# A change to a kernel

A Trainium2 kernel in raw Bass. Each change is traced through the code before it is run; then its result is given, and at the end why.

## The inputs

From the reference program:

~~~python
D_MODEL = 1024
BATCH = 1
SEQ = 512
DEPTH = 1
DEC_BATCH = 8
DEC_SEQ = 1
PAST_LEN = 2048
PAGE_SIZE = 128
EPS = 1e-6
POOL_WINDOWS = (2, 4, 8, 16)
N_POOL_GROUPS = len(POOL_WINDOWS)
D_POOL = D_MODEL
POOL_GROUP = D_POOL // N_POOL_GROUPS
POOL_HIST = max(POOL_WINDOWS) - 1
ATT_GROUPS = ((128, 1), (512, 4), (2048, 16))
N_ATT_GROUPS = len(ATT_GROUPS)
N_SLOTS = 8
HEAD_DIM = 64
N_HEADS = N_ATT_GROUPS * N_SLOTS
D_ATT = N_HEADS * HEAD_DIM
D_ATT_OUT = N_SLOTS * HEAD_DIM
D_FF = 2816
CONV_W = 3
D_IN = D_POOL + 3 * D_ATT + 2 * D_MODEL
IN_SPLITS = (D_POOL, D_POOL + D_ATT, D_POOL + 2 * D_ATT, D_POOL + 3 * D_ATT, D_POOL + 3 * D_ATT + D_MODEL)
kernel_name = 'hybrid_pool_dilated_attn_convffn_step'
_drawn_inputs = setup_inputs
def setup_inputs(seed: int = 0) -> dict:
    key = jax.random.key(seed)
    ks = jax.random.split(key, 28)
    f32 = jnp.float32
    def nrm(k, shape, s=1.0):
        return jax.random.normal(k, shape, f32) * s
    def gain(k):
        return 1.0 + nrm(k, (DEPTH, D_MODEL), 0.05)
    L = [min(win, PAST_LEN) for win, _ in ATT_GROUPS]
    return {
        'x_prompt': nrm(ks[0], (BATCH, SEQ, D_MODEL)),
        'x_sample': nrm(ks[1], (DEC_BATCH, DEC_SEQ, D_MODEL)),
        'c_prompt': nrm(ks[2], (BATCH, D_MODEL)),
        'c_sample': nrm(ks[3], (DEC_BATCH, D_MODEL)),
        'cache_k_w128': nrm(ks[4], (DEPTH, DEC_BATCH, L[0], N_SLOTS, HEAD_DIM)),
        'cache_v_w128': nrm(ks[5], (DEPTH, DEC_BATCH, L[0], N_SLOTS, HEAD_DIM)),
        'cache_k_w512': nrm(ks[6], (DEPTH, DEC_BATCH, L[1], N_SLOTS, HEAD_DIM)),
        'cache_v_w512': nrm(ks[7], (DEPTH, DEC_BATCH, L[1], N_SLOTS, HEAD_DIM)),
        'cache_k_w2048': nrm(ks[8], (DEPTH, DEC_BATCH, L[2], N_SLOTS, HEAD_DIM)),
        'cache_v_w2048': nrm(ks[9], (DEPTH, DEC_BATCH, L[2], N_SLOTS, HEAD_DIM)),
        'state_pool': nrm(ks[10], (DEPTH, DEC_BATCH, POOL_HIST, D_POOL)),
        'state_conv': nrm(ks[11], (DEPTH, DEC_BATCH, CONV_W - 1, 2 * D_FF)),
        'w_ada': nrm(ks[12], (DEPTH, D_MODEL, 6 * D_MODEL), 0.5 * D_MODEL ** -0.5),
        'b_ada': nrm(ks[13], (DEPTH, 6 * D_MODEL), 0.01),
        'g_pre_mix': gain(ks[14]),
        'g_post_mix': gain(ks[15]),
        'g_pre_ffn': gain(ks[16]),
        'g_post_ffn': gain(ks[17]),
        'w_in': nrm(ks[18], (DEPTH, D_MODEL, D_IN), D_MODEL ** -0.5),
        'w_pool_map': nrm(ks[19], (DEPTH, N_POOL_GROUPS, POOL_GROUP, POOL_GROUP), POOL_GROUP ** -0.5),
        'pool_scale': 1.0 + nrm(ks[20], (DEPTH, D_POOL), 0.1),
        'w_proj_pool': nrm(ks[21], (DEPTH, D_POOL, D_MODEL), D_POOL ** -0.5),
        'w_proj_att': nrm(ks[22], (DEPTH, D_ATT_OUT, D_MODEL), D_ATT_OUT ** -0.5),
        'w_out': nrm(ks[23], (DEPTH, D_MODEL, D_MODEL), D_MODEL ** -0.5),
        'w_up': nrm(ks[24], (DEPTH, D_MODEL, 2 * D_FF), D_MODEL ** -0.5),
        'w_conv': nrm(ks[25], (DEPTH, CONV_W, 2 * D_FF), CONV_W ** -0.5),
        'b_conv': nrm(ks[26], (DEPTH, 2 * D_FF), 0.01),
        'w_down': nrm(ks[27], (DEPTH, D_FF, D_MODEL), D_FF ** -0.5),
    }
def setup_inputs(seed=0):
    import zlib
    import numpy as np
    out = dict(_drawn_inputs(seed))
    spreads = {}
    factors = {'b_ada': 3.604, 'g_post_mix': 4.027, 'g_post_ffn': 4.133, 'b_conv': 8.0}
    for name, (base, spread) in spreads.items():
        noise = np.random.default_rng([zlib.crc32(name.encode()), seed]).standard_normal(out[name].shape)
        drawn = base * np.exp(spread * noise) if base else spread * noise
        out[name] = jnp.asarray(drawn.astype(out[name].dtype))
    for name, factor in factors.items():
        out[name] = (out[name] * factor).astype(out[name].dtype)
    return out
~~~

## The kernel

This version passes the check below. Parts that the changes do not touch are left out, as marked.

~~~python
from contextlib import ExitStack
import concourse.bass as bass
from concourse import mybir
F32 = mybir.dt.float32
F32R = mybir.dt.float32r
BF16 = mybir.dt.bfloat16
ALU = mybir.AluOpType
ACT = mybir.ActivationFunctionType
AX_X = mybir.AxisListType.X
P = 128
D = 1024
KT = D // P
# ... lines 13 to 48 left out
SADA = 8
OADA = SADA + PAIRS
FIRST, MIDDLE = SADA // 2, OADA // 2
LATE = 12 - MIDDLE
UNITS = (
    [("pair", p, k) for p in range(PAIRS) for k in range(NU)] + [("map", m, 0) for m in range(2)] + [("pp", m, 0) for m in range(8)]
    + [("pa", m, 0) for m in range(4)] + [("out", m, 0) for m in range(8)] + [("up", i, h) for i in range(FT) for h in range(2)]
    + [("down", m, part) for m in range(8) for part in range(3)]
)
N = {u: n for n, u in enumerate(UNITS)}
MID = [("map", 0), ("map", 1)] + [("pp", q) for q in range(8)] + [("pa", q) for q in range(4)]
SUMS = (
    [("pair", p, k) for p in range(PAIRS) for k in range(NU) if (p, k) != (0, 2)] + [("map", i) for i in range(8)] + [("pp", i) for i in range(8)]
    + [("pa", i) for i in range(8)] + [("out", i) for i in range(8)] + [("up", i, h) for i in range(FT) for h in range(2)]
    + [("down", m) for m in range(8)]
)
SUM = {s: i for i, s in enumerate(SUMS)}
THIRD = ("pair", 0, 2)
PLACE = {0: 0, 1: 1, 2: 2, 3: 3}
for n in range(4, len(UNITS)):
    if UNITS[n] == ("up", 0, 1):
        PLACE[n] = 3
    elif UNITS[n] == ("out", 2, 0):
        PLACE[n] = 2
    elif UNITS[n] == ("down", 7, 2):
        PLACE[n] = 4
    elif UNITS[n][0] != "map":
        PLACE[n] = 1 - PLACE[max(m for m in PLACE if PLACE[m] < 2)]
LAST = {n: max(m for m in PLACE if m < n and PLACE[m] == PLACE[n]) for n in PLACE if any(PLACE[m] == PLACE[n] for m in PLACE if m < n)}
LAST_ROWS = [(0, slice(0, D)), (1, slice(0, D)), (2, slice(0, D)), (3, slice(0, D // 2)), (3, slice(D // 2, D))]
SPLITS = sorted(PLACE)
SPLIT = {n: i for i, n in enumerate(SPLITS)}
def tiles(x):
    return x.rearrange("(k p) n -> p k n", p=P)
def unit_cols(n):
    return 6 * P if UNITS[n][0] == "down" and UNITS[n][2] == 2 else UW
def program(nc, ins, outs):
    w_in, w_up, w_down = ins["w_in"][0], ins["w_up"][0], ins["w_down"][0]
    w_ada, w_out = ins["w_ada"][0], ins["w_out"][0]
    caches = [(ins[f"cache_k_w{w}"], ins[f"cache_v_w{w}"]) for w in WINS]
    scratch = nc.dram_tensor("sample_qkv", (3 * NG, NB, DA), F32, kind="Internal").ap()
    with ExitStack() as ctx:
        def sem(name):
            return ctx.enter_context(nc.semaphore(name))
        def psum(name, shape):
            return ctx.enter_context(nc.psum_tensor(name, shape, F32))
        top = [2048]
        def region(nbytes):
            at = top[0]
            top[0] = at + (nbytes + 31) // 32 * 32
            assert top[0] <= 229344, top[0]
            return at
        def put(name, shape, dt, at):
            return nc.alloc_sbuf_tensor_at(name, [P, *shape], dt, offset=at)
        def new(name, shape, dt=F32):
            n = 2 if dt == BF16 else 4
            for s in shape:
                n *= s
            return put(name, shape, dt, region(n))
# ... lines 108 to 110 left out
        ffn_rows = put("ffn_rows", [4, D], F32, r_act)
        ffnb = put("ffnb", [2, TC], F32, r_act + FULL)
        ys_rows = put("ys_rows", [D], F32, r_act + FULL + 2 * TC * 4)
        r_x = region(4 * D * 4 + KT * NB * 4)
        x_rows, xsT = put("x_rows", [4, D], F32, r_x), put("xsT", [KT, NB], F32, r_x + 4 * D * 4)
# ... lines 116 to 122 left out
        xs_rows = put("xs_rows", [D], F32, r_z + FULL)
        c_rows, c_tanh, c_silu = (put(n, [D], F32, r_z + FULL + 4096 * i) for i, n in ((1, "c_rows"), (2, "c_tanh"), (3, "c_silu")))
# ... lines 125 to 127 left out
        mix_rows = put("mix_rows", [4, D], F32, r_u)
# ... lines 129 to 135 left out
        hist_rows = put("hist_rows", [D], F32, r_ada + 2048)
# ... lines 137 to 152 left out
        r_last = r_act + FULL + 2 * TC * 4 + D * 4
# ... lines 154 to 157 left out
        S = new("S", [2, 2, 256])
# ... lines 159 to 164 left out
        x_sq = put("x_sq", [2, D], F32, r_s)
        sq, ssq = put("sq", [2, TC], F32, r_s), put("ssq", [TC], F32, r_s + 2 * TC * 4)
        mixb, un = put("mixb", [2, TC], F32, r_s + 3 * TC * 4), put("un", [4, TP], F32, r_s + 3 * TC * 4)
        x_new_sq = put("x_new_sq", [2, D], F32, r_s)
# ... lines 169 to 181 left out
        nrm, x_sum, xn_sum = new("nrm", [6, 4 + NB]), new("x_sum", [5]), new("xn_sum", [4])
        mixS, sSq, sSum = new("mixS", [KT, NB]), new("sSq", [KT, NB]), new("sSum", [NB])
# ... lines 184 to 189 left out
        small = new("small", [KT, NB])
# ... lines 191 to 208 left out
        tail_rows = put("tail_rows", [D], F32, r_pw)
# ... lines 210 to 242 left out
        def sum_in(s):
            return third if s == THIRD else accv[SUM[s] % 2]
        psX, psN = psT[:, 512:1024], [psS[:, 512:1024], psT[:, 0:512]]
        rs_s = nrm[:, 5, 4:].unsqueeze(1).to_broadcast([P, KT, NB])
# ... lines 247 to 256 left out
        raw_full = [sem(f"raw_full{i}") for i in range(RAW)]
        ada_in = [sem(f"ada_in{i}") for i in range(8)]
        kS_full = [sem(f"kS_full{i}") for i in range(4)]
        vS_full = sem("vS_full")
        ada_done, ada_rowed, folded, ada_out = sem("ada_done"), sem("ada_rowed"), sem("folded"), sem("ada_out")
        q_full, pr_zeroed, pv_done = [sem(f"q_full{i}") for i in range(4)], sem("pr_zeroed"), sem("pv_done")
        masks_ready, o_rowed = sem("masks_ready"), sem("o_rowed")
        hi_ready, lo_ready = sem("hi_ready"), sem("lo_ready")
        unit_done, part_done = sem("unit_done"), sem("part_done")
        acc_free = [sem("acc_free0"), sem("acc_free1")]
        c_loaded, vec_loaded, hist_loaded, conv_loaded = (
            sem(x) for x in ("c_loaded", "vec_loaded", "hist_loaded", "conv_loaded"))
        x_loaded, x_summed = [sem(f"x_loaded{t}") for t in range(4)], sem("x_summed")
        pool_k, pool_step, pooled = sem("pool_constants"), sem("pool_step"), sem("pooled")
        dve_step = sem("dve_step")
        c_tanhed, c_ready, silu_turned, silu_out, vec_turned, vec_out = (
            sem(x) for x in ("c_tanhed", "c_ready", "silu_turned", "silu_out", "vec_turned", "vec_out"))
        xs_loaded = sem("xs_loaded")
        x_turned, x_out, xs_turned, xs_out, hist_turned, hist_ready = (
            sem(x) for x in ("x_turned", "x_out", "xs_turned", "xs_out", "hist_turned", "hist_ready"))
        rs_out, third_free = sem("rs_out"), sem("third_free")
        squared, summed, mean_ready, std_ready, rooted, rs_ready = (
            sem(x) for x in ("squared", "summed", "mean_ready", "std_ready", "rooted", "rs_ready"))
        xr_ready, gained, us_ready = sem("xr_ready"), sem("gained"), sem("us_ready")
        u_ready, act_ready, act_split, x_upd = sem("u_ready"), sem("act_ready"), sem("act_split"), sem("x_upd")
        us_hid, mix_out, mix_turned, rows_out = sem("us_hid"), sem("mix_out"), sem("mix_turned"), sem("rows_out")
        x_new_summed, xs_new_summed, xn_dve, xn_act, xn_turned, xn_taken = (
            sem(x) for x in ("x_new_summed", "xs_new_summed", "xn_dve", "xn_act", "xn_turned", "xn_taken"))
        ys_upd, hsc_ready = sem("ys_upd"), sem("hsc_ready")
        v_turned, k_turned, v_nat, k_nat = sem("v_turned"), sem("k_turned"), sem("v_nat"), sem("k_nat")
        v_out, k_out = [sem(f"v_out{g}") for g in range(NG)], [sem(f"k_out{i}") for i in range(2)]
        scored, maxed, expd, turned, copied, valued, o_taken = (
            sem(x) for x in ("scored", "maxed", "expd", "turned", "copied", "valued", "o_taken"))
        stat_moved, gap_ready, wgt_ready, share_ready, share_spread, o_joined, o_hid, o_lod = (
            sem(x) for x in ("stat_moved", "gap_ready", "wgt_ready", "share_ready", "share_spread", "o_joined", "o_hid", "o_lod"))
        smpT_ready, rows_turned, smp_ready, smp_stored, smp_back, new_rows = (
            sem(x) for x in ("smpT_ready", "rows_turned", "smp_ready", "smp_stored", "smp_back", "new_rows"))
        tail_turned, tail_ready, tail_stored = sem("tail_turned"), sem("tail_ready"), sem("tail_stored")
        pooled_split, mixed_hid, merged, merged_split = sem("pooled_split"), sem("mixed_hid"), sem("merged"), sem("merged_split")
        prod_done, score_sum, smp_in, smp_max, smp_exp = sem("prod_done"), sem("score_sum"), sem("smp_in"), sem("smp_max"), sem("smp_exp")
        o_new_ready, smp_turned, pr_ready, smp_summed, os_hid, os_lod = (
            sem(x) for x in ("o_new_ready", "smp_turned", "pr_ready", "smp_summed", "os_hid", "os_lod"))
# ... lines 299 to 306 stand in the diff
            eng.wait_ge(unit_done, N[u] + 1)
        def evacuated(eng, s):
            if s == THIRD:
                eng.wait_ge(third_free, 1)
            else:
                eng.wait_ge(acc_free[SUM[s] % 2], SUM[s] // 2 + 1)
        @block.sync
        def _(sp):
            def unit(u, src):
                n = N[u]
                if n >= RAW and n - RAW in SPLIT:
                    sp.wait_ge(lo_ready, SPLIT[n - RAW] + 1)
                elif n >= RAW:
                    sp.wait_ge(unit_done, n - RAW + 1)
                sp.dma_start(raw[:, n % RAW, 0:unit_cols(n)].rearrange("p (k n) -> p k n", n=src.shape[-1]), src).then_inc(raw_full[n % RAW], 16)
            def block_of(w, at, cols=P):
                return tiles(w)[:, :, at:at + cols]
            def ada_load(s):
                if s == SADA - 2:
                    sp.wait_ge(c_ready, 1)
                    sp.wait_ge(xs_turned, 1)
                    sp.wait_ge(x_summed, 5)
                if s == SADA - 1:
                    sp.wait_ge(c_ready, 1)
                    sp.wait_ge(silu_turned, 1)
                if s == SADA:
# ... lines 333 to 378 left out
            for t in range(4):
                sp.dma_start(x_rows[:, t, :], ins["x_prompt"][0, t * P:(t + 1) * P]).then_inc(x_loaded[t], 16)
# ... lines 381 to 389 left out
            def pair_unit(n):
                _, p, k = UNITS[n]
                if k < 9:
                    g, part = divmod(k, 3)
                    at = p * P + (D + part * NG * DA + g * DA)
                elif k < 11:
                    at = p * 2 * P + (k - 9) * P
                else:
                    at = p * 2 * P + (D + 3 * NG * DA + (k - 11) // 2 * D + (k - 11) % 2 * P)
# ... lines 399 to 523 left out
                unit(("out", m, 0), block_of(w_out, m * P))
                if m == 1:
                    ada_load(OADA)
                    ada_load(OADA + 1)
                    sp.dma_start(conv_rows[0:2 * FT, :, :], ins["state_conv"][0].rearrange("b j (m c) -> m (b j) c", c=P)).then_inc(conv_loaded, 16)
                if 3 <= m < 6:
                    ada_load(OADA + 2 * m - 4)
                    ada_load(OADA + 2 * m - 3)
            for i in range(FT):
                for h in range(2):
                    unit(("up", i, h), block_of(w_up, i * P + h * FF))
                    if i >= 2:
                        copy(2, 2 * i + h + 36)
                    if (i, h) == (1, 1):
                        for s in range(OADA + 8, OADA + 12):
                            ada_load(s)
            for m in range(8):
                for part in range(3):
                    r0, r1 = 8 * part, min(8 * part + 8, FT)
                    unit(("down", m, part), tiles(w_down)[:, r0:r1, m * P:(m + 1) * P])
                    if m < 6 and (3 * m + part) % 2:
                        copy(2, 80 + (3 * m + part) // 2)
                    if m < 4 and part == 2:
                        copy(2, 36 + m)
            sp.wait_ge(hu_rowed, 2)
            for j in range(CONV_TAIL):
# ... lines 550 to 556 stand in the diff
                sp.wait_ge(ys_ready, i + 1)
                sp.dma_start(outs["y"][1].rearrange("b t n -> (b t) n")[:, c], ys_rows[0:NB, c]).then_inc(y_out, 16)
            sp.wait_ge(y_out, 16 * (len(LAST_ROWS) + 2))
            sp.wait_ge(rows_done, 16 * (2 + CONV_TAIL))
            sp.wait_ge(new_rows, 16 * 2 * NG)
            sp.wait_ge(tail_stored, 32)
            sp.wait_ge(copy_done, 16 * 2 * (89 + 16 + 4))
            for i in range(2):
                sp.wait_ge(k_out[i], 16 * PAIRS * NG // 2)
            for g in range(NG):
                sp.wait_ge(v_out[g], 16 * PAIRS)
        @block.gpsimd
        def _(pool):
            n = [0]
            def step(ins_):
                n[0] += 1
                ins_.then_inc(pool_step, 1)
                pool.wait_ge(pool_step, n[0])
            step(pool.memset(ident[:, :], 0.0))
            step(pool.memset(ones[:, :], 1.0))
            step(pool.memset(eps[:, :], EPS))
            pool.affine_select(out=ident[:, :], in_=ident[:, :], compare_op=ALU.not_equal, fill=1.0, base=0,
                               pattern=[[-1, P]], channel_multiplier=1).then_inc(pool_k, 1)
            step(pool.memset(mask[:, :, :], 0.0))
            step(pool.memset(pw[:, :, 0:16], 0.0))
            for t in range(16):
                step(pool.memset(inv_count[:, t:t + 1], 1.0 / (t + 1)))
            step(pool.affine_select(out=mask[:, 0, :], in_=mask[:, 0, :], compare_op=ALU.is_ge, fill=NEG, base=0, pattern=[[1, P]], channel_multiplier=-1))
            for i in range(1, 4):
# ... lines 586 to 588 left out
                else:
                    step(ins_)
            for gi in range(4):
                win = 2 ** (gi + 1)
                evacuated(pool, ("pair", gi, 9))
                evacuated(pool, ("pair", gi, 10))
                t0 = 2 * gi
                step(pool.tensor_copy(u_tail[:, t0:t0 + 2, :], uT[:, t0:t0 + 2, TP - POOL_HIST:TC]))
                for t in (t0, t0 + 1):
                    u = uT[:, t, 0:TP]
                    step(pool.tensor_copy(pw[:, 0, 16:17], uT[:, t, 0:1]))
                    step(pool.tensor_tensor(pw[:, 0, 17:16 + TP], uT[:, t, 1:TP], uT[:, t, 0:TP - 1], ALU.add))
                    b = 0
                    for lv in range(1, gi + 1):
                        sh = 2 ** lv
                        step(pool.tensor_tensor(pw[:, 1 - b, 16:16 + TP], pw[:, b, 16:16 + TP], pw[:, b, 16 - sh:16 + TP - sh], ALU.add))
                        b = 1 - b
                    head = win - 1
                    step(pool.tensor_tensor(pw[:, b, 16:16 + head], pw[:, b, 16:16 + head], inv_count[:, 0:head], ALU.mult))
                    step(pool.tensor_scalar(pw[:, b, 16 + head:16 + TP], pw[:, b, 16 + head:16 + TP], 1.0 / win, 0.0, ALU.mult, ALU.add))
                    step(pool.tensor_tensor(u, pw[:, b, 16:16 + TP], u, ALU.subtract))
                if gi == 0:
                    pool.wait_ge(hist_ready, 1)
                us = uT[:, t0:t0 + 2, TP:TC]
                tmp = pw[:, 0, 16:32].rearrange("p (a b) -> p a b", a=2)
                step(pool.tensor_tensor(tmp, us, hist_sum[:, t0:t0 + 2, :], ALU.add))
                step(pool.tensor_scalar(tmp, tmp, 1.0 / win, 0.0, ALU.mult, ALU.add))
                pool.tensor_tensor(us, tmp, us, ALU.subtract).then_inc(pooled, 1)
                if gi < 3:
                    pool.wait_ge(pooled, gi + 1)
            for i in range(6):
                pool.wait_ge(kS_full[i % 4], 16 * (i // 4 + 1))
                pool.wait_ge(q_full[i % 4], 16 * (i // 4 + 1))
                for b in range(4):
                    ins_ = pool.tensor_tensor(kS[i][:, b, :], kS[i][:, b, :], qS[i][:, b, :], ALU.mult)
                ins_.then_inc(prod_done, 1)
            pool.wait_ge(prod_done, 6)
            pool.memset(prT[:, :, :], 0.0).then_inc(pr_zeroed, 1)
            for i in range(8):
                evacuated(pool, ("pa", i))
                pool.tensor_tensor(tha[:, i, :], tha[:, i, :], thp[:, i, :], ALU.add).then_inc(merged, 1)
            pool.wait_ge(tail_stored, 32)
            for i in range(FT):
# ... lines 632 to 637 stand in the diff
                if n not in SPLIT:
                    return
                act.wait_ge(raw_full[n % RAW], 16 * (n // RAW + 1))
                if n in LAST:
                    act.wait_ge(unit_done, LAST[n] + 1)
                act.activation(w_hi[PLACE[n]][:, 0:unit_cols(n)], raw[:, n % RAW, 0:unit_cols(n)], ACT.Copy).then_inc(hi_ready, 1)
            def free(s):
                return acc_free[SUM[s] % 2]
            def of(s):
                return accv[SUM[s] % 2]
            act.wait_ge(c_loaded, 32)
            act.activation(c_tanh[0:MC, :], c_rows[0:MC, :], ACT.Tanh, scale=0.5).then_inc(c_tanhed, 1)
            act.wait_ge(silu_turned, 1)
            act.activation(siluT[:, 0:KT * MC].rearrange("p (k c) -> p k c", k=KT), acc[1][:, 0, 0:KT * MC].rearrange("p (k c) -> p k c", k=KT),
                           ACT.Copy, scale=0.5).then_inc(silu_out, 1)
            for i in range(8):
                t, k0 = i // 2, i % 2 * 4
                act.wait_ge(x_turned, i + 1)
                act.activation(xT[:, k0:k0 + 4, t * P:(t + 1) * P], psT[:, 512 * (i % 2):512 * (i % 2) + 512].rearrange("p (a b) -> p a b", a=4), ACT.Copy).then_inc(x_out, 1)
            act.wait_ge(xs_turned, 1)
            act.activation(xsT[:, :, :], acc[0][:, 1, 256:256 + KT * NB].rearrange("p (a b) -> p a b", a=KT), ACT.Copy).then_inc(xs_out, 1)
            act.wait_ge(vec_turned, 1)
            act.activation(vec[:, :], acc[1][:, 1, 0:3 * 88], ACT.Copy).then_inc(vec_out, 1)
            def root(n):
                c = slice(0, 5 if n == 1 else 4 + NB)
                act.wait_ge(mean_ready, n)
                act.activation(nrm[:, 1, c], nrm[:, 0, c], ACT.Sqrt).then_inc(std_ready, 1)
# ... lines 665 to 668 left out
            for k in range(KT):
# ... lines 670 to 672 left out
                act.activation(act_hi[:, k, 0:TP], uT[:, k, 0:TP], ACT.Identity, bias=mod[:, k, PROMPT:MC], scale=a_m[:, k, PROMPT:MC]).then_inc(act_ready, 1)
# ... lines 674 to 688 left out
            def exps(p, i):
                for j in (2 * i, 2 * i + 1):
                    t, lo = p * STEPS + j, P if j == 0 else 0
                    for h in range(2):
                        act.wait_ge(maxed, 2 * t + h + 1)
                        act.activation(S[:, t % 2, h, lo:], S[:, t % 2, h, lo:], ACT.Exp, bias=stat[:, j // 4, 0, h, j % 4:j % 4 + 1], scale=-1.0,
# ... lines 695 to 701 left out
            for p in range(PAIRS):
                for what, k in TURN:
                    s = ("pair", p, k)
                    if what == "unit":
# ... lines 706 to 710 left out
                        if k < 9 and k % 3 != 2:
                            scale = 0.125 if k % 3 == 0 else 1.0
                            if k < 3:
                                act.activation(halves(qkvT[:, k, :]), of(s), ACT.Copy, scale=scale).then_inc(free(s), 1)
                            else:
                                act.activation(by_class(qkvT[:, k, :]), in_time(of(s)), ACT.Copy, scale=scale).then_inc(free(s), 1)
                        elif k >= 9:
                            dst = halves((uT, thp, tha)[(k - 9) // 2][:, 2 * p + (k - 9) % 2, :])
                            act.activation(dst, of(s), ACT.Copy if k < 11 else ACT.Tanh, scale=1.0 if k < 11 else 0.5).then_inc(free(s), 1)
# ... lines 720 to 736 left out
            for pos, (what, m) in enumerate(MID):
# ... lines 738 to 746 left out
                if what == "map":
                    for q in range(4):
# ... lines 749 to 753 left out
                        act.activation(halves(mix_hi[:, i, :]), of(("map", i)), ACT.Identity, scale=vec[:, 80 + i:81 + i]).then_inc(mixed_hid, 1)
                if (what, m) == ("pp", 6):
                    act.wait_ge(smp_max, 1)
                    act.activation(sc[0:NB * NS, :], sc[0:NB * NS, :], ACT.Exp, bias=bh_stat[0:NB * NS, 0:1], scale=1.0,
# ... lines 758 to 783 left out
            def taken(s, m, n, gg, b, scale):
                if m >= 2:
                    act.wait_ge(ssqd, 7 * (n // 8) + m - 1)
                act.activation(halves(sq[:, m % 2, :]), of(s), ACT.Square, scale=scale).then_inc(squared, 1)
                if m >= 2:
                    act.wait_ge(mix_turned, n - 1)
                act.activation(halves(b[:, m % 2, :]), of(s), ACT.Identity, scale=gg[:, m, PROMPT:MC]).then_inc(mix_out, 1)
            def last_rows(n, dst):
                act.wait_ge(mix_turned, n)
                act.activation(dst[:, :, 7 * P:], psX.rearrange("p (a b) -> p a b", a=4), ACT.Copy).then_inc(rows_out, 1)
# ... lines 794 to 813 left out
            for t in range(4):
# ... lines 815 to 817 left out
                act.activation(x_new_sq[:, t % 2, :], x_rows[:, t, :], ACT.Square, accum_out=xn_sum[:, t:t + 1]).then_inc(x_new_summed, 1)
# ... lines 819 to 822 left out
            act.wait_ge(rooted, 3)
            for t in (1, 3):
                act.activation(mix_rows[:, t, 2 * P:4 * P], x_rows[:, t, 2 * P:4 * P], ACT.Identity, scale=nrm[:, 5, t:t + 1]).then_inc(xn_act, 1)
            act.wait_ge(gained, 6)
            for k in range(KT):
                a, b = a_f[:, k, PROMPT:MC], mod[:, 24 + k, PROMPT:MC]
                if k % 2 == 0:
                    act.wait_ge(xn_turned, k + 1)
                    act.activation(act_hi[:, k, 0:TP], psN[0], ACT.Identity, bias=b, scale=a).then_inc(act_ready, 1)
                    if k == 0:
                        act.wait_ge(us_ready, 5)
                        act.activation(act_hi[:, :, TP:TC], small[:, :, :], ACT.Copy).then_inc(us_hid, 1)
                    if k >= 4:
                        act.wait_ge(act_split, 8 + k - 3)
                    act.activation(un[:, k % 4, :], psN[0], ACT.Identity, bias=b, scale=a).then_inc(xn_taken, 1)
# ... lines 838 to 841 left out
            for i in range(FT):
                m = i % 2
                for half in range(2):
# ... lines 845 to 852 left out
                    act.activation(halves(cv[half][m][:, :]), of(s), ACT.Identity, bias=bc, scale=w2).then_inc(free(s), 1)
# ... lines 854 to 866 left out
            for m in range(8):
                for part in range(3):
                    done(act, ("down", m, part))
                    split(N["down", m, part] + 2)
                    if (m, part) == (7, 1):
                        act.activation(seed[:, 9:10], eps[:, :], ACT.Sqrt)
                if m == 0:
                    act.wait_ge(gained, 7)
                if m < 7:
                    taken(("down", m), m, 8 + m, gg_f, ffnb, 1.0)
                if m == 5:
                    act.wait_ge(hu_turned, 1)
                    act.activation(hu_rows[0:2 * FT, 0:8, :].rearrange("p a b -> p (a b)"), psS[0:2 * FT, :], ACT.Copy).then_inc(hu_rowed, 1)
                    act.wait_ge(hu_turned, 2)
                    act.activation(hu_rows[0:2 * FT, 8:CONV_TAIL, :].rearrange("p a b -> p (a b)"), psT[0:2 * FT, 0:2 * P], ACT.Copy).then_inc(hu_rowed, 1)
            act.wait_ge(ssqd, 13)
            act.wait_ge(mix_turned, 14)
            for half in range(2):
                c = slice(half * HALF, (half + 1) * HALF)
                act.wait_ge(unit_done, N["down", 7, 2] + 1 + half)
                act.activation(sq[:, 1, c], of(("down", 7))[:, half, :], ACT.Square).then_inc(squared, 1)
                act.activation(ffnb[:, 1, c], of(("down", 7))[:, half, :], ACT.Identity, scale=gg_f[:, 7, PROMPT:MC]).then_inc(mix_out, 1)
                c = slice(2, 4 + NB) if half else slice(0, 2)
                act.wait_ge(mean_ready, 4 + half)
                act.activation(nrm[:, 1, c], nrm[:, 0, c], ACT.Sqrt).then_inc(std_ready, 1)
# ... lines 892 to 897 stand in the diff
                act.activation(ys_rows[0:NB, c], psS[0:NB, c], ACT.Copy).then_inc(ys_ready, 1)
        @block.vector
        def _(dve):
            n = [0]
            def mark(ins_):
                n[0] += 1
                ins_.then_inc(dve_step, 1)
                return n[0]
            def mine():
                dve.wait_ge(dve_step, n[0])
            def split(n):
                if n not in SPLIT:
                    return
                dve.wait_ge(hi_ready, SPLIT[n] + 1)
                cols = unit_cols(n)
                if n in LAST:
                    dve.wait_ge(unit_done, LAST[n] + 1)
                dve.tensor_tensor(w_lo[PLACE[n]][:, 0:cols], raw[:, n % RAW, 0:cols], w_hi[PLACE[n]][:, 0:cols].bitcast(F32), ALU.subtract).then_inc(lo_ready, 1)
            def free(s):
                return third_free if s == THIRD else acc_free[SUM[s] % 2]
            def of(s):
                return sum_in(s)
            def ada_evac(c):
                dve.wait_ge(ada_done, 2 * c + 2)
                if c >= 2:
                    dve.wait_ge(folded, c - 1)
# ... lines 924 to 936 left out
            bs, b2 = slice(0, NB * NS), slice(NB * NS, P)
# ... lines 938 to 951 left out
            for t in range(4):
# ... lines 953 to 955 left out
                dve.tensor_tensor_reduce(x_sq[:, t % 2, :], x_rows[:, t, :], x_rows[:, t, :], 1.0, 0.0, ALU.mult, ALU.add,
# ... lines 957 to 960 left out
            def inverse_root(n):
                c = slice(0, 5) if n == 1 else slice(0, 2) if n == 4 else slice(2, 4 + NB) if n == 5 else slice(0, 4 + NB)
                v, r0, h, r1 = nrm[:, 0, c], nrm[:, 2, c], nrm[:, 3, c], nrm[:, 5, c]
# ... lines 964 to 966 left out
                elif n == 3:
                    dve.wait_ge(x_new_summed, 4)
                    mark(dve.tensor_scalar(nrm[:, 0, 0:4], xn_sum[:, :], 1.0 / D, EPS, ALU.mult, ALU.add))
                    mine()
                    dve.wait_ge(summed, 2)
                    v, src = nrm[:, 0, 4:], psR[:, 4:]
# ... lines 973 to 975 left out
                dve.tensor_scalar(v, src, 1.0 / D, EPS, ALU.mult, ALU.add).then_inc(mean_ready, 1)
                v = nrm[:, 0, c]
                dve.wait_ge(std_ready, n)
                mark(dve.reciprocal(r0, nrm[:, 1, c]))
# ... lines 980 to 982 left out
                mark(dve.tensor_tensor(nrm[:, 4, c], h, r0, ALU.mult))
                mine()
                dve.scalar_tensor_tensor(r1, nrm[:, 4, c], 1.5, r0, ALU.add, ALU.mult).then_inc(rooted, 1)
# ... lines 986 to 998 left out
            mark(dve.tensor_tensor(small[:, :, :], xsT[:, :, :], rs_kept[:, TP:].unsqueeze(1).to_broadcast([P, KT, NB]), ALU.mult))
# ... lines 1000 to 1003 left out
            for j in range(4):
                c = slice(2 * j, 2 * j + 2)
# ... lines 1006 to 1009 left out
                mark(dve.tensor_tensor(small[:, c, :], small[:, c, :], a_m[:, c, 0:NB], ALU.mult))
                mine()
                dve.tensor_tensor(uT[:, c, TP:TC], small[:, c, :], mod[:, c, 0:NB], ALU.add).then_inc(us_ready, 1)
# ... lines 1013 to 1091 left out
            for p in range(PAIRS):
                for what, k in TURN:
                    s = ("pair", p, k)
                    if what == "unit":
                        if k < 9 and k % 3 == 2:
                            done(dve, s)
                            if k == 2:
                                dve.tensor_copy(halves(qkvT[:, k, :]), of(s)).then_inc(free(s), 1)
                            else:
                                dve.tensor_copy(by_class(qkvT[:, k, :]), in_time(of(s))).then_inc(free(s), 1)
# ... lines 1102 to 1105 left out
                    elif what == "v":
# ... lines 1107 to 1111 left out
                        if k == 2:
                            evacuated(dve, ("pair", p, 6))
                            evacuated(dve, ("pair", p, 7))
# ... lines 1115 to 1168 left out
            for pos, (what, m) in enumerate(MID):
                u = (what, m, 0)
                if what == "map":
                    for q in range(4):
                        i = 4 * m + q
                        dve.wait_ge(mixed_hid, i + 1)
                        dve.scalar_tensor_tensor(halves(mix_lo[:, i, :]), of(("map", i)), vec[:, 80 + i:81 + i], halves(mix_hi[:, i, :].bitcast(F32)),
                                                 ALU.mult, ALU.subtract).then_inc(free(("map", i)), 1)
# ... lines 1177 to 1181 left out
                if what == "pp":
# ... lines 1183 to 1193 left out
                    dve.scalar_tensor_tensor(v, v, 1.0, of(("pp", m)), ALU.add, ALU.mult).then_inc(free(("pp", m)), 1)
# ... lines 1195 to 1213 left out
                if what == "pa":
                    for q in range(2):
# ... lines 1216 to 1221 left out
                        dve.scalar_tensor_tensor(v, v, 1.0, of(("pa", i)), ALU.add, ALU.mult).then_inc(free(("pa", i)), 1)
# ... lines 1223 to 1245 left out
            def take_samples(s, n, gg):
                m = n % 8
                dve.wait_ge(mix_out, n + 1)
                dve.tensor_tensor(mixS[:, m, :], of(s)[:, 1, HALF - NB:], gg[:, m, 0:NB], ALU.mult).then_inc(free(s), 1)
            def rows(n, dst):
                m = n % 8
                dve.wait_ge(mix_turned, n + 1)
                dve.tensor_copy(dst[:, :, m * P:(m + 1) * P], psX.rearrange("p (a b) -> p a b", a=4)).then_inc(rows_out, 1)
            def update_samples():
                mark(dve.tensor_tensor(small[:, :, :], mixS[:, :, :], rs_s, ALU.mult))
                mine()
                return dve.tensor_tensor(xsT[:, :, :], xsT[:, :, :], small[:, :, :], ALU.add)
# ... lines 1258 to 1276 left out
            dve.wait_ge(rooted, 2)
            dve.wait_ge(rows_out, 8)
            for t in range(4):
                dve.scalar_tensor_tensor(x_rows[:, t, :], mix_rows[:, t, :], nrm[:, 5, t:t + 1], x_rows[:, t, :], ALU.mult, ALU.add).then_inc(x_upd, 1)
            mark(update_samples())
            mine()
            mark(dve.tensor_tensor(sSq[:, :, :], xsT[:, :, :], xsT[:, :, :], ALU.mult))
# ... lines 1284 to 1287 left out
            dve.wait_ge(rooted, 3)
            dve.wait_ge(x_upd, 4)
            def scaled(t, k0, nk):
                c = slice(k0 * P, (k0 + nk) * P)
                dve.tensor_scalar(mix_rows[:, t, c], x_rows[:, t, c], nrm[:, 5, t:t + 1], None, ALU.mult).then_inc(xn_dve, 1)
# ... lines 1293 to 1298 left out
            mark(dve.tensor_tensor(small[:, :, :], xsT[:, :, :], rs_s, ALU.mult))
            mine()
            mark(dve.tensor_tensor(small[:, :, :], small[:, :, :], a_f[:, :, 0:NB], ALU.mult))
            mine()
            dve.tensor_tensor(small[:, :, :], small[:, :, :], mod[:, 24:32, 0:NB], ALU.add).then_inc(us_ready, 1)
# ... lines 1304 to 1310 left out
            for k in range(KT):
                if k % 2 == 0:
                    normed_odd(k + 1)
                if k == 0:
                    dve.wait_ge(us_hid, 5)
                    mark(dve.tensor_tensor(act_lo[:, :, TP:TC], small[:, :, :], act_hi[:, :, TP:TC].bitcast(F32), ALU.subtract))
# ... lines 1317 to 1328 left out
            for i in range(FT):
                m = i % 2
                for half in range(2):
                    s, e = ("up", i, half), 2 * i + half
                    evacuated(dve, s)
# ... lines 1334 to 1337 left out
                    dve.scalar_tensor_tensor(c[:, 0:TP], h[:, 1:1 + TP], w1, c[:, 0:TP], ALU.mult, ALU.add).then_inc(tap1, 1)
                    dve.wait_ge(tap1, e + 1)
                    dve.scalar_tensor_tensor(c[:, 0:TP], h[:, 0:TP], w0, c[:, 0:TP], ALU.mult, ALU.add).then_inc(taps, 1)
                    if e:
                        split(N[s] + 2)
                    if e == 2:
                        modulation(MIDDLE + LATE - 2)
                    if e == 5:
                        modulation(MIDDLE + LATE - 1)
                        dve.wait_ge(ada_out, 12)
                        gains(gg_f, 0, KT, 40, 72, 0.0).then_inc(gained, 1)
                        mark(dve.memset(ssq[:, :], 0.0))
                        mine()
                dve.wait_ge(gelud, i + 1)
                dve.wait_ge(taps, 2 * i + 2)
                dve.tensor_tensor(gm[m][:, :], gm[m][:, :], cv[1][m][:, :], ALU.mult).then_inc(gated, 1)
                dve.wait_ge(g_hid, i + 1)
                dve.tensor_tensor(g_lo[:, i, :], gm[m][:, :], g_hi[:, i, :].bitcast(F32), ALU.subtract).then_inc(g_lod, 1)
            for m in range(8):
                for part in range(3):
                    split(N["down", m, part] + 2)
                    if m and part == 0:
                        rows(8 + m - 1, ffn_rows)
                add_square(8 + m, 7, m)
                if m < 7:
                    take_samples(("down", m), 8 + m, gg_f)
# ... lines 1364 to 1377 stand in the diff
        def _(pe):
            def blocks(s, slot, pairs, hi, lo, first=True, last=True, parts=(0, 1)):
                b = SUM[s] % 2
                for i, (blk_, t) in enumerate(pairs):
                    wh, wl = blk(w_hi[slot], blk_), blk(w_lo[slot], blk_)
                    for j, (w, x) in enumerate(((wh, hi), (wh, lo), (wl, hi))):
                        for half in parts:
                            ins_ = pe.matmul(acc[b][:, half, 0:HALF], w, x[:, t, half * HALF:(half + 1) * HALF],
                                             start=first and i == 0 and j == 0, stop=last and i == len(pairs) - 1 and j == 2)
                return ins_
            def one_half(s, slot, pairs, hi, lo, half):
                c = slice(half * HALF, (half + 1) * HALF)
                for i, (blk_, t) in enumerate(pairs):
                    wh, wl = blk(w_hi[slot], blk_), blk(w_lo[slot], blk_)
                    for j, (w, x) in enumerate(((wh, hi), (wh, lo), (wl, hi))):
                        ins_ = pe.matmul(acc[SUM[s] % 2][:, half, 0:HALF], w, x[:, t, c], start=i == 0 and j == 0, stop=i == len(pairs) - 1 and j == 2)
                return ins_
            def ready(u):
                pe.wait_ge(lo_ready, SPLIT[N[u]] + 1)
                return PLACE[N[u]]
            def take(s):
                if SUM[s] >= 2:
                    pe.wait_ge(acc_free[SUM[s] % 2], SUM[s] // 2)
            put_in = {"scores": 0, "adas": 0, "folds": 0, "stats": 0}
            def first_bank_read():
                if put_in["scores"]:
# ... lines 1404 to 1444 left out
            def turn(n, b):
                pe.wait_ge(mix_out, n + 1)
                if n:
                    pe.wait_ge(rows_out, n)
# ... lines 1449 to 1451 left out
            def turn_half(half):
                pe.wait_ge(mix_out, 16 + half)
                pe.wait_ge(rows_out, 15)
# ... lines 1455 to 1476 left out
            def spread():
                pe.wait_ge(rooted, 1)
                for j in range(5):
                    ins_ = pe.transpose(psT[:, j * P:(j + 1) * P], nrm[:, 5, j:j + 1].to_broadcast([P, P]), ident[:, :])
                ins_.then_inc(rs_ready, 1)
            for i in range(8):
# ... lines 1483 to 1487 left out
                for k in range(4):
                    at = 512 * (i % 2) + k * P
                    ins_ = pe.transpose(psT[:, at:at + P], x_rows[:, t, (k0 + k) * P:(k0 + k + 1) * P], ident[:, :])
# ... lines 1491 to 1537 left out
            def turn_hist():
                pe.wait_ge(hist_loaded, 16)
                evacuated(pe, THIRD)
# ... lines 1541 to 1545 left out
            def scores(p, i):
                if i == 0:
                    evacuated(pe, ("pair", p, 0))
                    evacuated(pe, ("pair", p, 1))
                if i == 2:
                    evacuated(pe, ("pair", p, 6))
                    evacuated(pe, ("pair", p, 7))
                first_bank_read()
                second_bank_read()
                for j in (2 * i, 2 * i + 1):
                    for c in range(1 if j < 4 else 2):
                        for h in range(2):
                            rows = slice(64 * h, 64 * h + 64)
# ... lines 1559 to 1629 left out
            for p in range(PAIRS):
                for what, k in TURN:
# ... lines 1632 to 1639 left out
                    elif what == "v":
                        evacuated(pe, ("pair", p, 3 * k + 2))
# ... lines 1642 to 1646 left out
                    elif what == "k":
                        evacuated(pe, ("pair", p, 3 * k + 1))
# ... lines 1649 to 1668 left out
            def map_unit(m):
                n = N["map", m, 0]
                pe.wait_ge(raw_full[n % RAW], 16 * (n // RAW + 1))
                for q in range(4):
# ... lines 1673 to 1675 left out
                    for kt in range(2):
                        w = blk(raw[:, n % RAW, :], 4 * (q // 2) + 2 * kt + d)
                        for half in range(2):
                            ins_ = pe.matmul(acc[SUM["map", i] % 2][:, half, 0:HALF], w, uT[:, 2 * g + kt, half * HALF:(half + 1) * HALF],
# ... lines 1680 to 1692 left out
            def sample_values():
                pe.wait_ge(pr_ready, 1)
                pe.wait_ge(vS_full, 96)
                for g in range(NG):
                    for j in range(4):
                        for h in range(2):
                            rows = slice(64 * (j % 2) + 32 * h, 64 * (j % 2) + 32 * h + 32)
# ... lines 1700 to 1710 left out
            for pos, (what, m) in enumerate(MID):
# ... lines 1712 to 1724 left out
                if what == "pp":
                    take(("pp", m))
                    if m == 0:
                        evacuated(pe, ("map", 7))
# ... lines 1729 to 1767 left out
            def late_ada(s):
# ... lines 1769 to 1773 left out
                if s % 2 == 0 and c == LATE - 1:
                    pe.wait_ge(rows_out, 8)
# ... lines 1776 to 1807 left out
            evacuated(pe, ("out", 6))
# ... lines 1809 to 1866 left out
            def down_part(m, part, parts=(0, 1)):
                slot = ready(("down", m, part))
                pairs = [(i, 8 * part + i) for i in range(min(8, FT - 8 * part))]
                return blocks(("down", m), slot, pairs, g_hi, g_lo, first=part == 0, last=part == 2, parts=parts)
            for m in range(8):
                take(("down", m))
# ... lines 1873 to 1878 left out
                if m == 5:
# ... lines 1880 to 1882 left out
                    for j in range(CONV_TAIL):
                        ins_ = pe.transpose((psS[0:2 * FT, j * P:(j + 1) * P] if j < 8 else psT[0:2 * FT, (j - 8) * P:(j - 7) * P]), hu_tail[:, :, j], ident[:, :])
                        if j in (7, CONV_TAIL - 1):
                            ins_.then_inc(hu_turned, 1)
            down_part(7, 0, (1,))
            pe.wait_ge(hu_rowed, 1)
# ... lines 1889 to 1897 left out
            evacuated(pe, ("down", 6))
# ... lines 1899 to 1907 left out
            pe.wait_ge(hu_rowed, 2)
            pe.wait_ge(mean_ready, 4)
            pe.wait_ge(ys_upd, 1)
            for k in range(KT):
                ins_ = pe.transpose(psS[0:NB, k * P:(k + 1) * P], xsT[:, k, :], ident[:, :])
                if k % 4 == 3:
                    ins_.then_inc(ys_turned, 1)
def kernel(**inputs):
# ... lines 1916 to 1928 left out
    outs = {"y": (out("y_prompt", 1, TP, D), out("y_sample", NB, 1, D)), "new": []}
    for w in WINS:
        outs["new"].append([(out(f"{x}{w}_prompt", 1, 1, min(w, TP), NS, HD), out(f"{x}{w}_sample", 1, NB, w, NS, HD)) for x in "kv"])
    outs["pool"] = (out("pool_prompt", 1, 1, POOL_HIST, D), out("pool_sample", 1, NB, POOL_HIST, D))
# ... lines 1933 to 1936 left out
~~~

## The check

Each version is built for the chip and then run in the instruction-level simulator with its race detector on. The run must end, and the outputs must be finite and agree with the reference within bounds. A version can fail by a data race, a semaphore race, a deadlock, NaN or inf, wrong values, a read of memory that it has not written, or a refusal by the build. The simulator fills memory that was never written with NaN and refuses most reads of bytes that still belong to an earlier tile.

## Change 1, to the kernel above

~~~diff
--- before.py
+++ after.py
@@ -299,8 +299,8 @@
         conv_used, conv_turned, ssqd = sem("conv_used"), sem("conv_turned"), sem("ssqd")
         tap1, taps, hu_tailed, gelud, gated, g_hid, g_lod = (
             sem(x) for x in ("tap1", "taps", "hu_tailed", "gelud", "gated", "g_hid", "g_lod"))
-        hu_turned, hu_rowed, y_turned, ys_turned, y_ready, ys_ready, y_out = (
-            sem(x) for x in ("hu_turned", "hu_rowed", "y_turned", "ys_turned", "y_ready", "ys_ready", "y_out"))
+        hu_turned, hu_rowed, y_last, ys_turned, y_ready, ys_ready, y_out = (
+            sem(x) for x in ("hu_turned", "hu_rowed", "y_last", "ys_turned", "y_ready", "ys_ready", "y_out"))
         silu_zeroed, copy_done, rows_done = sem("silu_zeroed"), sem("copy_done"), sem("rows_done")
         block = ctx.enter_context(nc.Block())
         def done(eng, u):
@@ -550,7 +550,10 @@
                 o = outs["conv"][0][0, 0, j] if j < 2 else outs["conv"][1][0, j - 2, 1]
                 sp.dma_start(o.rearrange("(m c) -> m c", c=P), hu_rows[0:2 * FT, j, :]).then_inc(rows_done, 16)
             for i, (t, c) in enumerate(LAST_ROWS):
-                sp.wait_ge(y_ready, i + 1)
+                if i < len(LAST_ROWS) - 1:
+                    sp.wait_ge(y_ready, i + 1)
+                else:
+                    sp.wait_ge(y_last, 1)
                 sp.dma_start(outs["y"][0][0, t * P:(t + 1) * P, c], ffn_rows[:, t, c]).then_inc(y_out, 16)
             for i in range(2):
                 c = slice(512 * i, 512 * i + 512)
@@ -632,6 +635,12 @@
                 for half in range(2):
                     evacuated(pool, ("up", i, half))
                     pool.tensor_copy(hu_tail[:, i + half * FT:i + half * FT + 1, :], he[half][i % 2][:, 2 + TP - 2:2 + TC].unsqueeze(1)).then_inc(hu_tailed, 1)
+            evacuated(pool, ("down", 7))
+            pool.wait_ge(rooted, 5)
+            step(pool.tensor_tensor(small[:, :, :], mixS[:, :, :], rs_s, ALU.mult))
+            pool.tensor_tensor(xsT[:, :, :], xsT[:, :, :], small[:, :, :], ALU.add).then_inc(ys_upd, 1)
+            pool.wait_ge(rows_out, 18)
+            pool.tensor_tensor(ffn_rows[:, 3, D // 2:], ffn_rows[:, 3, D // 2:], x_rows[:, 3, D // 2:], ALU.add).then_inc(y_last, 1)
         @block.scalar
         def _(act):
             def split(n):
@@ -892,6 +901,8 @@
                 act.wait_ge(mix_turned, 16 + half)
                 act.activation(ffn_rows[:, 2 * half:2 * half + 2, 7 * P:], psX.rearrange("p (a b) -> p a b", a=4)[:, 2 * half:2 * half + 2, :],
                                ACT.Copy).then_inc(rows_out, 1)
+            act.wait_ge(rooted, 5)
+            act.activation(ffn_rows[:, 3, D // 2:], ffn_rows[:, 3, D // 2:], ACT.Identity, scale=nrm[:, 5, 3:4]).then_inc(rows_out, 1)
             for i in range(2):
                 c = slice(512 * i, 512 * i + 512)
                 act.wait_ge(ys_turned, i + 1)
@@ -1364,14 +1375,12 @@
             inverse_root(4)
             dve.wait_ge(rooted, 4)
             dve.wait_ge(rows_out, 16)
-            for t, c in LAST_ROWS:
+            for t, c in LAST_ROWS[:-1]:
                 if t == 2:
                     dve.wait_ge(mix_out, 17)
                     dve.tensor_tensor(mixS[:, 7, :], of(("down", 7))[:, 1, HALF - NB:], gg_f[:, 7, 0:NB], ALU.mult).then_inc(free(("down", 7)), 1)
                     inverse_root(5)
                     dve.wait_ge(rooted, 5)
-                    dve.wait_ge(free(("down", 7)), SUM["down", 7] // 2 + 1)
-                    update_samples().then_inc(ys_upd, 1)
                     dve.wait_ge(rows_out, 17)
                 dve.scalar_tensor_tensor(ffn_rows[:, t, c], ffn_rows[:, t, c], nrm[:, 5, t:t + 1], x_rows[:, t, c], ALU.mult, ALU.add).then_inc(y_ready, 1)
         @block.tensor
~~~

### Trace

1. The diff, hunk by hunk.
   - Semaphores: `y_turned` is replaced by `y_last`.
   - Sync queue: the fifth `y` store, for `(3, 512:1024)`, waits `y_last >= 1` instead of `y_ready >= 5`.
   - GpSimd tail: waits for `("down", 7)` and `rooted >= 5`, writes `small` and `xsT`, increments `ys_upd`, waits `rows_out >= 18`, adds `x_rows[:, 3, 512:]` into `ffn_rows[:, 3, 512:]` and increments `y_last`.
   - ScalarE tail: waits `rooted >= 5`, scales `ffn_rows[:, 3, 512:]` in place by `nrm[:, 5, 3:4]`, increments `rows_out`.
   - VectorE tail: loops over `LAST_ROWS[:-1]`, and loses the `acc_free` wait and `update_samples()`.

2. Names and counts. The printed lines no longer use `y_turned`; a use in an omitted line cannot be checked. `LAST_ROWS` has 5 entries, so VectorE increments `y_ready` for i = 0..3, giving 4. The sync queue waits 1, 2, 3, 4 and then `y_last` 1, which GpSimd raises once. `y_out` still gets 16 * 5 from these stores plus 32 for the samples, matching `16 * (len(LAST_ROWS) + 2)`. This closes.

3. The value of `rows_out`. The mix half ends at 8 (`rows_out, 8` is awaited before `x_upd`). In the down loop `rows(8 + m - 1, ffn_rows)` runs for m = 1..7, reaching 15, which `turn_half` awaits. The ScalarE half loop adds 16 (half 0, rows t = 0, 1) and 17 (half 1, t = 2, 3). The new activation makes 18. Could VectorE's wait for 17 be met by the wrong increment? Increments 16, 17 and 18 all come from ScalarE, whose queue is strict FIFO by the Trainium skill's PSUM page, and VectorE has already waited for 16. The new increment follows 17 in the same queue. No different increment can stand in for the 17th.

4. Sample update on GpSimd. It reads `mixS[:, 0..7, :]`, `rs_s = nrm[:, 5, 4:]` and `xsT`. VectorE writes `mixS[:, 7, :]` with `.then_inc(free(("down", 7)), 1)`, and `evacuated(pool, ("down", 7))` waits for exactly `SUM // 2 + 1`. Slots 0..6 come from `take_samples`, each also raising its `acc_free`. `nrm[:, 5, 2:12]` is the output of `inverse_root(5)`, whose last instruction raises `rooted` to 5. `xsT` was last written by the earlier `update_samples()`, which VectorE waits on with `mine()`. Between the two new GpSimd operations, `step` waits on `pool_step`, so `small` has landed before `xsT` is added. All operands are in SBUF, so the rule that GpSimd cannot touch PSUM is kept.

5. Is `small` still read by others? ScalarE copied it under `us_hid`, and VectorE waits `us_hid, 5` before its own read for `act_lo[:, :, TP:TC]`. Both are long before `rooted` 5. PE reads `xsT` only after `pe.wait_ge(ys_upd, 1)`, now raised by the last writer. Closed.

6. Deadlock on the new edges? GpSimd needs `rooted` 5, from VectorE; the printed part of VectorE's path to it waits `rows_out` 16, `mix_out` 17 and `std_ready` 5. ScalarE raises `mix_out` 17 and `std_ready` 5 in half 1, before its new wait on `rooted`. Then ScalarE gives 18, GpSimd gives `y_last`. PE's sample transposes need `ys_upd`, which GpSimd raises before its own wait for 18. ScalarE waits `ys_turned` only after the new activation. No cycle appears in the printed lines.

7. Now the scaling on ScalarE: who wrote `ffn_rows[:, 3, 512:1024]`? Columns 512:896 are m = 4, 5, 6, written by VectorE `tensor_copy` with `rows_out` up to 15. `rooted` 5 comes later from VectorE, after its wait for `rows_out` 16, and ScalarE waits for it. These columns are ordered. `nrm[:, 5, 3:4]` lies in `slice(2, 4 + NB)`, written before `rooted` 5. Ordered too.

8. Columns 896:1024 of t = 3 are written by ScalarE itself: `act.activation(ffn_rows[:, 2 * half:2 * half + 2, 7 * P:], ...)` with half = 1, rows t = 2 and 3, `.then_inc(rows_out, 1)` making 17. The very next ScalarE instructions are `act.wait_ge(rooted, 5)` and the in-place activation that reads 512:1024. Does `rooted` 5 imply that the 17th increment has happened? ScalarE's order for half 1 is: wait `mean_ready` 5, Sqrt raising `std_ready` to 5, wait `mix_turned` 17, then the copy raising `rows_out` to 17. `inverse_root(5)` needs `std_ready` 5, which comes before the copy. VectorE's `dve.wait_ge(rows_out, 17)` stands after `dve.wait_ge(rooted, 5)`, so `rooted` 5 is raised without it. Nothing in the chain covers the copy.

9. Does the queue order close it? ScalarE is FIFO in issue, but the Trainium skill's VectorE page says the pipeline drain is not a data-visibility fence. It reports a ScalarE accumulator output read stale by the next operation without a semaphore, and a tile's tail read stale on VectorE. The language asks for same-engine waits in deep pipelines. This kernel keeps that discipline elsewhere: `mine()`, `step`, `dve.wait_ge(tap1, e + 1)`, `dve.wait_ge(rooted, 4)` right after VectorE's own `inverse_root(4)`. Here there is a read after write on 128 columns of one row block with no `act.wait_ge(rows_out, 17)`. The old code did this scaling on VectorE after `dve.wait_ge(rows_out, 17)`; the move lost that wait. The overlap is certain on every run because the addresses are fixed.

10. GpSimd's final add reads `ffn_rows[:, 3, 512:]` after `rows_out` 18, raised by the in-place activation, and `x_rows[:, 3, 512:]`, last updated by VectorE at `x_upd` 4, which precedes `rooted` 5. VectorE's remaining i = 3 touches `ffn_rows[:, 3, 0:512]`, disjoint. The store waits `y_last`. These all close.

11. `acc_free` wait removed from VectorE: it guarded `mixS[:, 7, :]` for `update_samples()`, which moved to GpSimd together with an equivalent wait. Nothing left in VectorE's tail reads `mixS`. Closed.

12. Weighing: the arithmetic is the same up to rounding, and the counts and cross-engine edges hold. The one open place is ScalarE reading `ffn_rows[:, 3, 896:1024]` directly after its own write, separated only by a wait on `rooted` 5 that does not cover that write. The race detector is expected to report this pair. The small chance of a pass lies in the detector accepting ScalarE program order.

Verdict before the run: it fails with a data race (chance of passing: 8 in 100).

### Result

The version failed with a data race.

~~~text
RaceCondition: Single-core race (core 0)
READ(ffn_rows_51) without proper synchronization with prior op WRITE(ffn_rows_51) which is Activation instruction #563, but this READ is only synchronized with Activation instructions through #562.
Prior Instruction I-2689 : ACT Activation wait:S[mix_turned]>=17 out=[dt.float32@ffn_rows_51_set+2944:[[4096, 128], [1024, 2], [1, 128]]] in=[dt.float32@psT_set+768:[[1024, 128], [1, 256]], 0, 1, 0] func=ActivationFunctionType.Copy  update:S[rows_out]++1
Current Instruction I-2691 : ACT Activation wait:S[rooted]>=5 out=[dt.float32@ffn_rows_51_set+3584:[[4096, 128], [1, 512]]] in=[dt.float32@ffn_rows_51_set+3584:[[4096, 128], [1, 512]], 0, dt.float32@nrm_131_set+63:[[72, 128], [1, 1]], 0] func=ActivationFunctionType.Identity  update:S[rows_out]++1
~~~

## Trying a fix

Steps 8 and 9 found this fault. Prior #563 (I-2689) is the half 1 copy that raises `rows_out` to 17; current I-2691 is the in-place scaling behind `rooted` >= 5, synchronized only through #562. ScalarE has to wait for `rows_out` 17 before that read.

~~~diff
--- before.py
+++ after.py
@@ -903,4 +903,5 @@
                                ACT.Copy).then_inc(rows_out, 1)
             act.wait_ge(rooted, 5)
+            act.wait_ge(rows_out, 17)
             act.activation(ffn_rows[:, 3, D // 2:], ffn_rows[:, 3, D // 2:], ACT.Identity, scale=nrm[:, 5, 3:4]).then_inc(rows_out, 1)
             for i in range(2):
~~~

The 17th increment is attached to the copy, so the wait covers the write of columns 896:1024. It cannot deadlock: the copy precedes it in the queue. Increment 18 still follows the increments that VectorE's wait for 17 counts. The remaining risk is a race hidden so far, in GpSimd's reads of `mixS` or in its writes of `small` and `xsT`; `rooted` 5 probably orders these. Chance of passing: 87 in 100.

The patched version passed the check.

The run confirms that the added wait for `rows_out` 17 closes the reported pair, and it showed no second fault in the `small`, `xsT` and `mixS` handling that the forecast doubted; the patched version was not run on a chip. The patch cures the fault. It gives up only the freedom to start the scaling before the copy has completed; every part of the change stays. The printed code shows no other place to mend.

## Why change 1 failed

The deciding rule is that a read of what the same engine has just written needs a semaphore wait that covers the write, or an explicit drain between the two; queue order does not supply it. It comes from the message and is backed by the Trainium skill's VectorE page.

Before the change the scaling ran on VectorE, after `dve.wait_ge(rows_out, 17)`.

Chip harm is unclear: that page measured stale reads for a ScalarE accumulator output used as `scale` and for a VectorE tail, not for this tensor pair, which is also separated by a wait of unknown length.

The trace in hindsight. Steps 8 and 9 decided it and hold: "Nothing in the chain covers the copy". The first result settles step 12's doubt: the check does not accept ScalarE program order. It does not settle the chip. The patched version keeps the GpSimd sample update, the `ys_upd` handover and the `y_last` store, so its pass agrees with steps 4 to 6 and 10. Steps 3, 5 and 6 rested partly on left-out lines.

To carry over. When an operation moves to another engine, recheck its semaphore waits against every writer of its operands, including the new engine's own earlier writes; a wait on a chain that left the engine before such a write does not cover it.
